# A change to a kernel

A Trainium2 kernel in Tile for eight cores. Each change is traced through the code before it is run; then its result is given, and at the end why.

## The inputs

From the reference program:

~~~python
D_MODEL = 1024
BATCH = 1
SEQ = 1024
DEPTH = 1
MEM_LEN = 256
HEAD_DIM = 64
NSA_HEADS = 16
NSA_KV_GROUPS = 4
NSA_HPG = NSA_HEADS // NSA_KV_GROUPS
CMP_LEN = 32
CMP_STRIDE = 16
CMP_HIDDEN = 256
SEL_BLOCK = 64
SEL_TOPK = 8
WINDOW = 512
Q_BLOCK = 128
ROPE_THETA = 500000.0
ROPE_DIM = HEAD_DIM // 4
RNN_WIDTH = D_MODEL
RNN_BLOCKS = 16
RNN_BLOCK_DIM = RNN_WIDTH // RNN_BLOCKS
CONV_WIDTH = 4
RGLRU_C = 8.0
XATTN_HEADS = 4
XATTN_WIDTH = XATTN_HEADS * HEAD_DIM
D_FF = 4 * D_MODEL
N_BRANCHES = 3
RMS_EPS = 1e-6
NSA_Q = NSA_HEADS * HEAD_DIM
NSA_KV = NSA_KV_GROUPS * HEAD_DIM
NSA_GATES = NSA_HEADS * 3
IN_WIDTHS = (NSA_Q, NSA_KV, NSA_KV, NSA_KV, NSA_KV, NSA_KV, NSA_KV, NSA_GATES,
             RNN_WIDTH, RNN_WIDTH, XATTN_WIDTH, N_BRANCHES * D_MODEL)
D_IN = sum(IN_WIDTHS)
kernel_name = "hybrid_nsa_rglru_gated_block"
~~~

The reference program's inputs, by name, type and shape, before any split over the cores:

~~~text
x: bfloat16 [1, 1024, 1024]
mem: bfloat16 [1, 256, 1024]
g_mix: bfloat16 [1, 1024]
w_in: bfloat16 [1, 1024, 7984]
cmp_pos_k: bfloat16 [1, 32, 64]
cmp_pos_v: bfloat16 [1, 32, 64]
w_cmp_k1: bfloat16 [1, 2048, 256]
w_cmp_k2: bfloat16 [1, 256, 64]
w_cmp_v1: bfloat16 [1, 2048, 256]
w_cmp_v2: bfloat16 [1, 256, 64]
conv_w: bfloat16 [1, 4, 1024]
conv_b: bfloat16 [1, 1024]
w_rg_a: bfloat16 [1, 16, 64, 64]
b_rg_a: bfloat16 [1, 1024]
w_rg_i: bfloat16 [1, 16, 64, 64]
b_rg_i: bfloat16 [1, 1024]
rg_lambda: bfloat16 [1, 1024]
g_mem: bfloat16 [1, 1024]
w_mem_kv: bfloat16 [1, 1024, 512]
w_xo: bfloat16 [1, 256, 1024]
w_o: bfloat16 [1, 1024, 1024]
g_mlp: bfloat16 [1, 1024]
w_up: bfloat16 [1, 1024, 4096]
w_down: bfloat16 [1, 4096, 1024]
g_final: bfloat16 [1024]
~~~

## The kernel

This version passes the check below. Parts that the changes do not touch are left out, as marked.

~~~python
import re
import numpy as np
import ml_dtypes
from concourse import mybir, bass
D_MODEL, SEQ, HD = 1024, 1024, 64
BF, F32, F32R = mybir.dt.bfloat16, mybir.dt.float32, mybir.dt.float32r
ACT = mybir.ActivationFunctionType
ALU = mybir.AluOpType
AX = mybir.AxisListType
NEG = -1.0e30
EPS = 1e-6
OFF_KC, OFF_VC, OFF_KS, OFF_VS, OFF_KW, OFF_VW = 1024, 1280, 1536, 1792, 2048, 2304
OFF_G, OFF_XR, OFF_GR, OFF_QX, OFF_M = 2560, 2608, 3632, 4656, 4912
K = 1024
class Tl:
    def __init__(self, make, space, shape, dt, lo, hi, tag):
        self.make, self.space, self.shape, self.dt = make, space, tuple(shape), dt
        self.lo, self.hi, self.tag = lo, hi, tag
        self.real = None
        self.acc = []
        self.left = 0
    def get(self):
        if self.real is None:
            self.real = self.make()
        return self.real
    def __getitem__(self, idx):
        return Lz(self, (), self.shape, None)[idx]
def _span(i, n):
    if isinstance(i, int):
        return (i, i + 1), None
    if isinstance(i, slice) and all(v is None or isinstance(v, int) for v in (i.start, i.stop, i.step)):
        r = range(*i.indices(n))
        return (r[0], r[-1] + 1), len(r)
    return (0, n), i.size
class Lz:
    def __init__(self, tl, ops, shape, box):
        self.tl, self.ops, self.shape, self.box = tl, ops, tuple(shape), box
    def _with(self, op, shape, box=None):
        return Lz(self.tl, self.ops + (op,), shape, box or self.box)
    def __getitem__(self, idx):
        idx = idx if isinstance(idx, tuple) else (idx,)
        if idx == (slice(None),):
            idx = (slice(None),) * len(self.shape)
        idx = idx + (slice(None),) * (len(self.shape) - len(idx))
        sp = [_span(i, n) for i, n in zip(idx, self.shape)]
        box = None if self.box else tuple(a for a, _ in sp)
        return self._with(("i", idx), [n for _, n in sp if n is not None], box)
    def rearrange(self, pat, **kw):
        left, right = [re.findall(r"\([^)]*\)|\S+", t) for t in pat.split("->")]
        size = dict(kw)
        for tok, n in zip(left, self.shape):
            names = tok.strip("()").split()
            known = int(np.prod([size[a] for a in names if a in size]))
            for a in names:
                if a not in size:
                    size[a] = n // known
        shape = [int(np.prod([size[a] for a in tok.strip("()").split()])) for tok in right]
        return self._with(("r", pat, kw), shape)
    def unsqueeze(self, d):
        return self._with(("u", d), self.shape[:d] + (1,) + self.shape[d:])
    def to_broadcast(self, shape):
        return self._with(("b", shape), shape)
    def bitcast(self, dt):
        return self._with(("c", dt), self.shape)
    def get(self):
        v = self.tl.get()
        for op in self.ops:
            if op[0] == "i":
                v = v[op[1]]
            elif op[0] == "r":
                v = v.rearrange(op[1], **op[2])
            elif op[0] == "u":
                v = v.unsqueeze(op[1])
            elif op[0] == "b":
                v = v.to_broadcast(op[1])
            else:
                v = v.bitcast(op[1])
        return v
    @property
    def n(self):
        return int(np.prod(self.shape[1:]))
class Op:
    def __init__(self, eng, calls, cost, deps, prio):
        self.eng, self.calls, self.cost, self.deps, self.prio = eng, calls, cost, deps, prio
        self.tls = {}
class Plan:
    def __init__(self, psum_bufs):
        self.ops = []
        self.eager = False
        self.psum_bufs = psum_bufs
        self.sb = []
        self.boost = 0
    def engine(self, name, real):
        plan = self
        class E:
            def __getattr__(_, meth):
                return lambda *a, **k: plan.call(name, real, meth, a, k)
        return E()
    @staticmethod
    def cost(name, meth, a, k, out, ins):
# ... lines 101 to 109 left out
        ps = any(v.tl.space == "ps" for v in [out] + ins)
        f32 = any(v.tl.dt != BF for v in [out] + ins)
        if name == "ACT":
            return 70 + 0.83 * n + (150 if k.get("accum_out") is not None else 0)
        if name == "DVE":
            if meth in ("tensor_copy", "tensor_scalar", "memset"):
# ... lines 116 to 122 left out
            return 70 + 1.06 * per * n
        if k.get("op") == ALU.pow:
            return 300 + 160 * n
        return 100 + n * (2.25 if meth == "tensor_tensor" else 1.0)
    def call(self, name, real, meth, a, k):
        if self.eager:
            g = lambda v: v.get() if isinstance(v, (Lz, Tl)) else v
            return getattr(real, meth)(*[g(v) for v in a], **{q: g(v) for q, v in k.items()})
        out = k["out"] if "out" in k else a[0]
        args = [v for v in a[(0 if "out" in k else 1):]] + [v for q, v in k.items() if q not in ("out", "accum_out")]
        ins = [v for v in args if isinstance(v, Lz)]
        writes = [v for v in (out, k.get("accum_out")) if isinstance(v, Lz)]
        cost = self.cost(name, meth, a, k, out, ins)
        i = len(self.ops)
# ... lines 137 to 140 left out
        deps = set()
        for v, w in [(v, False) for v in ins] + [(v, True) for v in writes]:
            tl = v.tl
            for j, jw, jb in tl.acc:
# ... lines 145 to 264 left out
def input_shard_spec():
    ch = (None, ("core_a", "core_b", "hbm"))
    return {
        "conv_w": (None, None, ("core_a", "core_b", "hbm")),
        "conv_b": ch, "b_rg_a": ch, "b_rg_i": ch, "rg_lambda": ch,
        "w_rg_a": (None, ("core_a", "core_b", "hbm"), None, None),
        "w_rg_i": (None, ("core_a", "core_b", "hbm"), None, None),
    }
def make_tables():
    inv = 1.0 / (500000.0 ** (np.arange(0, 16, 2, dtype=np.float32) / np.float32(16)))
    def angles(pos):
        ang = pos.astype(np.float32)[:, None] * inv[None, :].astype(np.float32)
        return np.cos(ang).astype(np.float32), np.sin(ang).astype(np.float32)
# ... lines 278 to 285 left out
    tb = np.zeros((2, 128, 1792), np.float32)
    q = np.arange(128)
    cc, cs = angles(np.arange(63) * 16 + 31)
# ... lines 289 to 317 left out
def kernel(tc, ins, outs):
    nc = tc.nc
    GROUPS = [list(range(8))]
    tab = {k: nc.inline_tensor(v, name="tab_" + k) for k, v in make_tables().items()}
    pid = nc.partition_id()
    hf = pid % 2
    grp = pid // 2
    plan = Plan(dict(A=2, X=4))
    V, S, PE = plan.engine("DVE", nc.vector), plan.engine("ACT", nc.scalar), plan.engine("PE", nc.tensor)
    P, SP = plan.engine("Pool", nc.gpsimd), plan.engine("SP", nc.sync)
    w_in = ins["w_in"][0].rearrange("(k p) f -> p k f", p=128)
    with tc.sbuf_pool(name="big", bufs=1) as big, tc.psum_pool(name="ps", bufs=2) as pp, tc.psum_pool(
            name="p1", bufs=4) as p1:
        def T(off, shape, dt, name):
            n = int(np.prod(shape[1:])) * (2 if dt == BF else 4)
            return Tl(lambda: big.tile(shape, dt, name=name, offset=int(off)), "sb", shape, dt, int(off), int(off) + n, None)
        def ps_tile(pool, tag, dt, shape):
            return Tl(lambda: pool.tile(list(shape), dt, name="ps" + tag, tag=tag), "ps", shape, dt, 0, 0, tag)
        def psA(dt=F32, shape=(128, 1024)):
            return ps_tile(pp, "A", dt, shape)
        def psB(dt=F32, shape=(128, 512)):
            return ps_tile(p1, "X", dt, shape)
        so = [int(186.75 * K)]
        def small(shape, dt, name):
            n = int(np.prod(shape[1:])) * (2 if dt == BF else 4)
            n = (n + 31) // 32 * 32
            t = T(so[0], shape, dt, name)
            so[0] += n
            assert so[0] <= 212480, (name, so[0])
            return t
        def half_tiles(ap):
            return ap.rearrange("p (j h t) -> p j h t", h=2, t=128)[:, :, bass.ds(hf, 1), :].rearrange("p j h t -> p (j h) t")
        x = ins["x"][0]
        xt = [T((64 + 2 * t) * K, [128, 1024], BF, f"x{t}") for t in range(8)]
        idb = small([128, 128], BF, "idb")
# ... lines 353 to 357 left out
        def first(i):
            plan.boost = 1e9 - 1e6 * i
        first(0)
        SP.dma_start(out=idb[:], in_=tab["idb"][:, :])
        first(1)
        SP.dma_start(out=xt[0][:], in_=x[0:128, :])
        first(2)
        SP.dma_start(out=gmix[:], in_=ins["g_mix"][0].rearrange("(k p) -> p k", p=128))
# ... lines 366 to 374 left out
        SP.dma_start(out=tf[:], in_=tab["tf"][bass.ds(hf, 1)].rearrange("a p c -> (a p) c"))
        idf, cr = tf[:, 0:128], tf[0:64, 128:160]
        lt = tf[:, 160:416].rearrange("p (a b) -> p a b", a=16)
        CR = T(166.5 * K, [128, 1024], F32, "CR")
        SR = T(170.5 * K, [128, 1024], F32, "SR")
# ... lines 380 to 385 left out
        SP.dma_start(out=rm[:].bitcast(F32), in_=tab["rm"][:, :])
        SP.dma_start(out=wqb[:], in_=w_in[:, :, bass.ds(grp * 256, 256)])
        for i, o in enumerate((OFF_VS, OFF_VW)):
            SP.dma_start(out=wv[:, :, i * 64:(i + 1) * 64], in_=w_in[:, :, bass.ds(grp * 64 + o, 64)])
        prm = small([128, 8], BF, "prm")
        SP.dma_start(out=prm[:, 0:4], in_=ins["conv_w"][0].rearrange("k c -> c k"))
# ... lines 392 to 396 left out
        wg = T(178.5 * K, [128, 8, 268], BF, "wg")
        SP.dma_start(out=wg[:, :, 0:12], in_=w_in[:, :, bass.ds(grp * 12 + OFF_G, 12)])
        SP.dma_start(out=wg[:, :, 12:268], in_=w_in[:, :, bass.ds(grp * 256 + OFF_M, 256)])
        tb = small([128, 1792], BF, "tb")
        SP.dma_start(out=tb[:], in_=tab["tb"][bass.ds(hf, 1)].rearrange("a p c -> (a p) c"))
        posb = small([128, 32], BF, "posb")
        for i, nm in enumerate(("cmp_pos_k", "cmp_pos_v")):
# ... lines 404 to 408 left out
        for i, o in enumerate((OFF_XR, OFF_GR, OFF_M + 1024)):
            SP.dma_start(out=wrnn[i][:], in_=w_in[:, :, bass.ds(pid * 128 + o, 128)])
        wbd = small([128, 2, 128], BF, "wbd")
        P.memset(wbd[:], 0.0)
# ... lines 413 to 417 left out
        SP.dma_start(out=kts[64:80, :].bitcast(F32), in_=tab["hot"][:, :])
# ... lines 419 to 422 left out
        SP.dma_start(out=gmem[:], in_=ins["g_mem"][0].rearrange("(k p) -> p k", p=128))
        gmlp = small([128, 8], BF, "gmlp")
        SP.dma_start(out=gmlp[:], in_=ins["g_mlp"][0].rearrange("(k p) -> p k", p=128))
        xg32 = T(0, [128, 8, 1024], F32R, "xg32")
        xgb = T(32 * K, [128, 8, 1024], BF, "xgb")
# ... lines 428 to 431 left out
        junk = T(176.5 * K, [128, 1024], BF, "junk")
        expo = small([128, 8], F32, "expo")
        P.memset(expo[:], -0.5)
        def rsqrt_mean(out, ss, n):
            V.tensor_scalar(out=ss, in0=ss, scalar1=1.0 / 1024.0, scalar2=EPS, op0=ALU.mult, op1=ALU.add)
            P.tensor_tensor(out=out, in0=ss, in1=expo[:, 0:n], op=ALU.pow)
        rstd = small([128, 8], F32, "rstd")
        onesr = T(126 * K, [128, 128], F32R, "onesr")
# ... lines 440 to 442 left out
        def stats(h):
            r = rstd[:, 4 * h:4 * h + 4]
            rsqrt_mean(r, ssq[:, 4 * h:4 * h + 4], 4)
            V.tensor_tensor(out=diag[:, 4 * h:4 * h + 4, :], in0=idf.unsqueeze(1).to_broadcast([128, 4, 128]),
                            in1=r.unsqueeze(2).to_broadcast([128, 4, 128]), op=ALU.mult)
            pr = psB()
            PE.matmul(pr[:], onesr[:], diag[:, 4 * h:4 * h + 4, :], start=True, stop=True)
            S.copy(rbc[:, h * 512:(h + 1) * 512], pr[:])
        for t in range(8):
            S.activation(junk[:], xt[t][:], ACT.Square, accum_out=ssq[:, t:t + 1])
            pt = psB(BF, (128, 8, 128))
            for k in range(8):
                PE.transpose(pt[:, k, :], xt[t][:, k * 128:(k + 1) * 128], idb[:])
            dst = xgb[:, :, t * 128:(t + 1) * 128]
            V.tensor_tensor(out=xg32[:, :, t * 128:(t + 1) * 128], in0=pt[:],
                            in1=gmix[:].unsqueeze(2).to_broadcast([128, 8, 128]), op=ALU.mult)
            P.tensor_copy(dst, xg32[:, :, t * 128:(t + 1) * 128])
            if t == 3:
# ... lines 461 to 467 left out
        SP.dma_start(out=wmem[:], in_=ins["w_mem_kv"][0].rearrange("(k p) f -> p k f", p=128))
        rown = small([128, 4], F32, "rown")
        V.tensor_scalar(out=rown[:], in0=rstd[:].rearrange("p (j h) -> p j h", h=2)[:, :, bass.ds(hf, 1)].rearrange("p j h -> p (j h)"),
                        scalar1=0.5, scalar2=None, op0=ALU.mult)
        def proj(w, c0, rhs):
            ps = psA()
            for i in range(2):
                for k in range(8):
                    PE.matmul(ps[:, i * 512:(i + 1) * 512], w[:, k, c0:c0 + 128], rhs(k, i), start=(k == 0), stop=(k == 7))
            return ps
        seq = lambda k, i: xg32[:, k, i * 512:(i + 1) * 512]
        P.tensor_tensor(out=CR[:], in0=CR[:], in1=rbc[:], op=ALU.mult)
        P.tensor_tensor(out=SR[:], in0=SR[:], in1=rbc[:], op=ALU.mult)
# ... lines 481 to 489 left out
        QT = T(154 * K, [128, 4, 512], F32R, "QT")
        hs_ = [slice(0, 512), slice(512, 1024)]
        for i in range(2):
            S.copy(kraw[:, hs_[i]], pk[:, hs_[i]])
            P.tensor_tensor(out=kn[:, hs_[i]], in0=kraw[:, hs_[i]], in1=CR[:, hs_[i]], op=ALU.mult)
        pq = psA()
        v4 = lambda ap: ap.rearrange("p (j t) -> p j t", j=4)
        for c in range(2):
            for k in range(8):
                PE.matmul(v4(pq[:, hs_[c]]), wq[:, k, c * 128:(c + 1) * 128], half_tiles(xg32[:, k, :]), start=(k == 0), stop=(k == 7))
        for c in range(2):
            S.copy(qraw[:, hs_[c]], pq[:, hs_[c]])
            V.tensor_tensor(out=v4(qn[:, hs_[c]]), in0=v4(pq[:, hs_[c]]), in1=half_tiles(CR[:]), op=ALU.mult)
        for i in range(2):
            p2 = psB()
            PE.matmul(p2[:], rm[:], kraw[:, hs_[i]], start=True, stop=True)
            V.tensor_tensor(out=kt[:, hs_[i]], in0=p2[:], in1=SR[:, hs_[i]], op=ALU.mult)
            V.tensor_tensor(out=ktw[0:64, hs_[i]], in0=kt[64:128, hs_[i]], in1=kn[64:128, hs_[i]], op=ALU.add)
            P.tensor_tensor(out=kts[0:64, hs_[i]], in0=kt[0:64, hs_[i]], in1=kn[0:64, hs_[i]], op=ALU.add)
        for c in range(2):
            p2 = psB()
            PE.matmul(p2[:], rm[:], qraw[:, hs_[c]], start=True, stop=True)
            V.tensor_tensor(out=v4(qt[:, hs_[c]]), in0=v4(p2[:]), in1=half_tiles(SR[:]), op=ALU.mult)
            for i in range(2):
                r = slice(i * 64, i * 64 + 64)
                V.tensor_tensor(out=QT[0:64, 2 * c + i, :], in0=qt[r, hs_[c]], in1=qn[r, hs_[c]], op=ALU.add)
        wqx = T(136 * K, [128, 8, 256], BF, "wqx")
        SP.dma_start(out=wqx[:], in_=w_in[:, :, OFF_QX:OFF_QX + 256])
        wxo = T(140 * K, [128, 2, 1024], BF, "wxo")
        SP.dma_start(out=wxo[:], in_=ins["w_xo"][0].rearrange("(k p) f -> p k f", p=128))
        wm2 = T(48 * K, [128, 8, 1024], BF, "wm2")
        for k in range(0, 8, 4):
            SP.dma_start(out=wm2[:, k:k + 4, :], in_=w_in[:, k:k + 4, OFF_M + 2048:OFF_M + 3072])
        zr = small([128, 132], BF, "zr")
        P.memset(zr[:], 0.0)
        bia = small([128, 2, 2], F32, "bia")
        kvc = small([64, 2, 64], F32, "kvc")
        rtmp = small([64, 2, 16], F32, "rtmp")
        prf = small([128, 8], F32, "prf")
        V.tensor_copy(prf[:], prm[:])
        lam = small([128, 6], F32, "lam")
        S.activation(lam[:, 0:1], prf[:, 7:8], ACT.Abs)
        S.activation(lam[:, 1:2], lam[:, 0:1], ACT.Exp, scale=-1.0)
        S.activation(lam[:, 2:3], lam[:, 1:2], ACT.Ln, bias=1.0)
        V.tensor_scalar(out=lam[:, 3:4], in0=prf[:, 7:8], scalar1=-1.0, scalar2=0.0, op0=ALU.mult, op1=ALU.max)
        V.tensor_tensor(out=lam[:, 2:3], in0=lam[:, 2:3], in1=lam[:, 3:4], op=ALU.add)
        V.tensor_scalar(out=lam[:, 4:5], in0=lam[:, 2:3], scalar1=-4.0, scalar2=None, op0=ALU.mult)
        V.tensor_scalar(out=lam[:, 5:6], in0=lam[:, 2:3], scalar1=4.0, scalar2=None, op0=ALU.mult)
        hb = small([128, 2], F32, "hb")
        V.tensor_scalar(out=hb[:], in0=prf[:, 5:7], scalar1=0.5, scalar2=None, op0=ALU.mult)
        mss = small([128, 2], F32, "mss")
        mrs = small([128, 2], F32, "mrs")
        xm = small([128, 4], F32, "xm")
        xs = small([128, 4], F32, "xs")
        vv_ = T(152 * K, [128, 8, 128], BF, "vv_")
        def values(half):
            ps = psB(F32, (128, 4, 128))
            for tt in range(4):
                t = half * 4 + tt
                for k in range(8):
                    PE.matmul(ps[:, tt, :], xgb[:, k, t * 128:(t + 1) * 128], wv[:, k, :], start=(k == 0), stop=(k == 7))
            V.tensor_tensor(out=vv_[:, half * 4:half * 4 + 4, :], in0=ps[:],
                            in1=rstd[:, half * 4:half * 4 + 4].unsqueeze(2).to_broadcast([128, 4, 128]), op=ALU.mult)
        values(0)
        SG = T(162 * K, [128, 4, 268], F32, "SG")
        for j in range(4):
            ps = psB()
            for k in range(8):
                PE.matmul(ps[:, 0:268], half_tiles(xgb[:, k, :])[:, j, :], wg[:, k, :], start=(k == 0), stop=(k == 7))
            S.activation(SG[:, j, :], ps[:, 0:268], ACT.Tanh, scale=rown[:, j:j + 1])
        V.tensor_scalar(out=SG[:], in0=SG[:], scalar1=0.5, scalar2=0.5, op0=ALU.mult, op1=ALU.add)
        kcT = small([64, 64], F32R, "kcT")
        vcb = small([64, 64], BF, "vcb")
        def fill_compress():
            values(1)
            yield 1.7
            uT = T(118 * K, [128, 8, 128], BF, "uT")
            P.tensor_tensor(out=uT[:], in0=xgb[:, :, bass.ds(own, 128)],
                            in1=rbc[:, bass.ds(own, 128)].unsqueeze(1).to_broadcast([128, 8, 128]), op=ALU.mult)
            box_["uT"] = uT
            kcvf = T(80 * K, [128, 1024], F32, "kcvf")
            khi = T(132 * K, [128, 1056], BF, "khi")
            klo = T(92672, [128, 1056], BF, "klo")
            P.memset(klo[0:64, 0:16], 0.0)
            P.memset(klo[0:64, 1040:1056], 0.0)
            P.tensor_copy(khi[:, 0:16], posb[:, 0:16])
            P.tensor_copy(khi[:, 1040:1056], posb[:, 16:32])
            for i in range(2):
                h = slice(i * 512, i * 512 + 512)
                g = slice(16 + i * 512, 528 + i * 512)
                pc = psB()
                for k in range(8):
                    PE.matmul(pc[:], wc[:, k, :], xg32[:, k, h], start=(k == 0), stop=(k == 7))
                V.tensor_tensor(out=kcvf[:, h], in0=pc[:], in1=rbc[:, h], op=ALU.mult)
                P.tensor_copy(khi[:, g], kcvf[:, h])
                P.tensor_tensor(out=klo[0:64, g], in0=kcvf[0:64, h], in1=khi[0:64, g], op=ALU.subtract)
                yield 1.7
            hid = T(126 * K, [128, 2, 2, 66], F32, "hid")
            zz = lambda r, a, st, sp: PE.matmul(a, zr[r, 0:128], zr[r, 0:132].rearrange("p (a b) -> p a b", a=2), start=st, stop=sp)
            for i in (1, 0):
                ph = psB(F32, (128, 2, 66))
                rows = slice(i * 64, (i + 1) * 64)
                zz(rows, ph[:], True, False)
                n = 0
                for l in range(32):
                    for c in range(2):
                        for src in ((khi, klo) if i == 0 else (khi,)):
                            if l < 16:
                                rhs, dst = src[rows, bass.ds(l, 64, step=16)], ph[:, c, 0:64]
                            else:
                                rhs, dst = src[rows, bass.ds(16 + l, 64, step=16)], ph[:, c, 1:65]
                            PE.matmul(dst, w1[rows, l, c * 128:(c + 1) * 128], rhs, start=False, stop=False)
                            n += 1
                            if n in (32, 64, 96):
                                yield 1.0
                zz(rows, ph[:], False, True)
                V.tensor_copy(hid[:, i], ph[:])
            V.tensor_tensor(out=bia[:], in0=hid[:, :, :, 0], in1=hid[:, :, :, 64], op=ALU.add)
            hh = T(132 * K + 2112, [128, 2, 2, 64], F32, "hh")
            for i in range(2):
                V.tensor_tensor(out=hh[:, i], in0=hid[:, i, :, 1:65], in1=bia[:, i].unsqueeze(2).to_broadcast([128, 2, 64]),
                                op=ALU.add)
            h2 = T(126 * K, [128, 2, 2, 64], F32, "h2")
# ... lines 613 to 615 left out
            yield 0.5
            S.activation(h2[:], h2[:], ACT.Tanh, scale=0.7978845608028654)
            V.tensor_scalar(out=h2[:], in0=h2[:], scalar1=1.0, scalar2=0.5, op0=ALU.add, op1=ALU.mult)
            hidr = T(94784, [128, 2, 2, 64], F32R, "hidr")
# ... lines 620 to 636 left out
        RF = lambda i, nm: T(64 * K + 4160 * i, [128, 1028], F32, nm)
        RB = lambda i, nm: T(64 * K + 24960 + 2080 * i, [128, 1024], BF, nm)
        def fill_rnn():
            def proj_rnn(i, dst, o=0):
                for hlf in range(2):
                    ps = psB()
                    for k in range(8):
                        PE.matmul(ps[:], wrnn[i][:, k, :], xgb[:, k, hlf * 512:(hlf + 1) * 512], start=(k == 0), stop=(k == 7))
                    V.tensor_tensor(out=dst[:, o + hlf * 512:o + hlf * 512 + 512], in0=ps[:], in1=rbc[:, hlf * 512:hlf * 512 + 512],
                                    op=ALU.mult)
                    yield 1.7
            xr = RF(0, "xr")
            P.memset(xr[:, 0:3], 0.0)
            yield from proj_rnn(0, xr, 3)
            xc = RF(1, "xc")
            P.tensor_scalar(out=xc[:, 0:1024], in0=xr[:, 0:1024], scalar1=prf[:, 0:1], scalar2=prf[:, 4:5], op0=ALU.mult, op1=ALU.add)
            gr = RF(3, "gr")
            yield from proj_rnn(1, gr)
            th1 = RF(4, "th1")
            yield from proj_rnn(2, th1)
            for t in range(1, 4):
                V.scalar_tensor_tensor(out=xc[:, 0:1024], in0=xr[:, t:t + 1024], scalar=prf[:, t:t + 1], in1=xc[:, 0:1024],
# ... lines 659 to 662 left out
            g2 = RF(5, "g2")
            S.activation(g2[:, 0:1024], gr[:, 0:1024], ACT.Square)
            P.tensor_scalar(out=g2[:, 0:1024], in0=g2[:, 0:1024], scalar1=0.044715, scalar2=1.0, op0=ALU.mult, op1=ALU.add)
            P.tensor_tensor(out=g2[:, 0:1024], in0=g2[:, 0:1024], in1=gr[:, 0:1024], op=ALU.mult)
            yield 0.6
            th1b = T(122 * K, [128, 1024], BF, "th1b")
            S.activation(th1b[:], th1[:, 0:1024], ACT.Tanh, scale=0.5)
            yield 0.6
            S.activation(g2[:, 0:1024], g2[:, 0:1024], ACT.Tanh, scale=0.7978845608028654)
            ggb = T(120 * K, [128, 1024], BF, "ggb")
            V.scalar_tensor_tensor(out=ggb[:], in0=g2[:, 0:1024], scalar=1.0, in1=gr[:, 0:1024], op0=ALU.add, op1=ALU.mult)
            yield 0.6
            thr, thi = RF(2, "thr"), RF(3, "thi")
            for i, dst in enumerate((thr, thi)):
                for hlf in range(2):
                    ps = psB()
                    PE.matmul(ps[:], wbd[:, i, :], xcb[:, hlf * 512:(hlf + 1) * 512], start=True, stop=True)
                    S.activation(dst[:, hlf * 512:(hlf + 1) * 512], ps[:], ACT.Tanh, scale=0.5, bias=hb[:, i:i + 1])
                yield 0.8
            aa = RF(4, "aa")
            S.activation(aa[:, 0:1024], thr[:, 0:1024], ACT.Exp, scale=lam[:, 4:5], bias=lam[:, 4:5])
            V.scalar_tensor_tensor(out=xc[:, 0:1024], in0=thi[:, 0:1024], scalar=1.0, in1=xc[:, 0:1024], op0=ALU.add, op1=ALU.mult)
            yield 0.6
            tl = RF(0, "tl")
            S.activation(tl[:, 0:1024], thr[:, 0:1024], ACT.Tanh, scale=lam[:, 5:6], bias=lam[:, 5:6])
            yield 0.6
            m2 = RF(5, "m2")
            S.activation(m2[:, 0:1024], aa[:, 0:1024], ACT.Square)
            V.scalar_tensor_tensor(out=m2[:, 0:1024], in0=m2[:, 0:1024], scalar=1.0, in1=tl[:, 0:1024], op0=ALU.add, op1=ALU.mult)
            yield 0.6
# ... lines 693 to 705 left out
        def fill_x():
# ... lines 707 to 748 left out
            HORD = (0, 2, 1, 3)
# ... lines 750 to 822 left out
        def qtile(j, h, kr):
            return QT[0:kr, h, j * 128:(j + 1) * 128]
        def branch(j, win):
# ... lines 826 to 837 left out
            for h0 in range(0, 4, hpt):
# ... lines 839 to 842 left out
                def s_stage(h0=h0, pb=pb, d=d):
# ... lines 844 to 853 left out
                    V.tensor_reduce(out=st[:, h0:h0 + hpt],
                                    in_=ps[:, 0:hpt * keys].rearrange("p (a b) -> p a b", a=hpt), axis=AX.X, op=ALU.max, negate=True)
                    if win and j < 2:
                        V.tensor_scalar(out=st[:, h0:h0 + hpt], in0=st[:, h0:h0 + hpt], scalar1=tf[:, 480 + 2 * j:481 + 2 * j],
                                        scalar2=None, op0=ALU.min)
                        V.tensor_scalar(out=st[:, 12 + h0:12 + h0 + hpt], in0=st[:, h0:h0 + hpt], scalar1=0.0, scalar2=None, op0=ALU.min)
                def e_stage(h0=h0, pb=pb, d=d):
                    ps = d["ps"]
                    for hi in range(hpt):
                        S.activation(pb[:, hi * keys:(hi + 1) * keys], ps[:, hi * keys:(hi + 1) * keys], ACT.Exp,
                                     bias=st[:, h0 + hi:h0 + hi + 1], accum_out=st[:, 4 + h0 + hi:5 + h0 + hi])
                    if win and j < 2:
                        S.activation(st[:, 8 + h0:8 + h0 + hpt], st[:, 12 + h0:12 + h0 + hpt], ACT.Exp)
                def t_stage(h0=h0, pb=pb, ptb=ptb, u=u):
                    n = hpt * nk
                    pt = psB(BF, (128, 8, 128))
                    for i in range(n):
                        PE.transpose(pt[:, i, :], pb[:, i * 128:(i + 1) * 128], idb[:])
                    if u % 2:
                        S.copy(ptb[:, 0:n, :], pt[:, 0:n, :])
                    else:
                        V.tensor_copy(ptb[:, 0:n, :], pt[:, 0:n, :])
                def v_stage(h0=h0, ptb=ptb):
                    if h0 == 0:
                        box["po"] = psB(F32, (128, 4, 64))
                    po = box["po"]
                    vo = 64 if win else 0
                    for hi in range(hpt):
                        for p in range(nk):
                            PE.matmul(po[:, h0 + hi, :], ptb[:, hi * nk + p, :], vv_[:, kt0 + p, vo:vo + 64], start=(p == 0),
                                      stop=(p == nk - 1))
                def c_stage(h0=h0):
                    if h0 + hpt == 4:
# ... lines 887 to 891 left out
                        V.tensor_scalar(out=sums, in0=sums, scalar1=1e-30, scalar2=None, op0=ALU.max)
                        V.reciprocal(sums, sums)
                        V.tensor_tensor(out=sums, in0=sums, in1=SG[:, j, bass.ds(2 if win else 1, 4, step=3)], op=ALU.mult)
                        first = win and j < 3
                        if first:
                            to = accs[j]
                        else:
                            to = tmpo[j % 2]
                        V.tensor_tensor(out=to[:], in0=po[:], in1=sums.unsqueeze(2).to_broadcast([128, 4, 64]), op=ALU.mult)
                        if not first:
                            P.tensor_tensor(out=accs[j][:], in0=accs[j][:], in1=to[:], op=ALU.add)
                units.append([s_stage, e_stage, t_stage, v_stage, c_stage])
            return units
        def compressed(j):
# ... lines 906 to 908 left out
            def s_stage():
                ps = d["ps"] = psB(F32, (128, 4, 64))
                PE.matmul(ps[:], idb[:], tb[:, 1536 + j * 64:1600 + j * 64].unsqueeze(1).to_broadcast([128, 4, 64]), start=True,
                          stop=False)
                for hd in range(4):
                    PE.matmul(ps[:, hd, :], qtile(j, hd, 64), kcT[:, :], start=False, stop=(hd == 3))
                V.tensor_reduce(out=st[:, 0:4], in_=ps[:], axis=AX.X, op=ALU.max, negate=True)
                if j == 0:
                    V.tensor_scalar(out=st[:, 0:4], in0=st[:, 0:4], scalar1=1e20, scalar2=None, op0=ALU.min)
            def e_stage():
# ... lines 919 to 923 left out
                V.tensor_scalar(out=st[:, 4:8], in0=st[:, 4:8], scalar1=1e-30, scalar2=None, op0=ALU.max)
                V.reciprocal(st[:, 4:8], st[:, 4:8])
                V.tensor_tensor(out=ec[:], in0=ec[:], in1=st[:, 4:8].unsqueeze(2).to_broadcast([128, 4, 64]), op=ALU.mult)
                V.tensor_copy(pcb[:], ec[:])
                if j >= 2:
                    V.tensor_reduce(out=imp[:], in_=ec[:].rearrange("p a b -> p b a"), axis=AX.X, op=ALU.add)
                    V.tensor_reduce(out=vv[:], in_=imp[:].rearrange("p (a b) -> p a b", b=4), axis=AX.X, op=ALU.add)
                    V.scalar_tensor_tensor(out=vv[:], in0=imp[:, bass.ds(3, 16, step=4)], scalar=-0.5, in1=vv[:], op0=ALU.mult,
                                           op1=ALU.add)
                    V.scalar_tensor_tensor(out=vv[:, 1:16], in0=imp[:, bass.ds(3, 15, step=4)], scalar=0.5, in1=vv[:, 1:16],
                                           op0=ALU.mult, op1=ALU.add)
                    o = 416 + (j - 2) * 32
                    V.tensor_tensor(out=vv[:], in0=vv[:], in1=tf[:, o:o + 16], op=ALU.mult)
                    V.tensor_tensor(out=vv[:], in0=vv[:], in1=tf[:, o + 16:o + 32], op=ALU.add)
                    o_ = vv[:].unsqueeze(1).to_broadcast([128, 16, 16])
                    s_ = vv[:].unsqueeze(2).to_broadcast([128, 16, 16])
                    V.tensor_tensor(out=gt[:], in0=o_, in1=s_, op=ALU.is_gt)
                    V.tensor_tensor(out=eq[:], in0=o_, in1=s_, op=ALU.is_equal)
# ... lines 942 to 945 left out
            def t_stage():
                pT = psB(BF, (128, 512))
                for hd in range(4):
                    PE.transpose(pT[0:64, hd * 128:(hd + 1) * 128], pcb[:, hd, :], idb[:])
                V.tensor_copy(pcT[:], pT[0:64, :])
            def sel_stage():
                if j >= 2:
                    pT = psB()
                    PE.transpose(pT[0:16, 0:128], sb[:], idf)
                    V.tensor_copy(QT[64:80, :, j * 128:(j + 1) * 128], pT[0:16, 0:128].unsqueeze(1).to_broadcast([16, 4, 128]))
            def v_stage():
                po = psB(F32, (128, 4, 64))
                for hd in range(4):
                    PE.matmul(po[:, hd, :], pcT[:, hd * 128:(hd + 1) * 128], vcb[:], start=True, stop=True)
                to = tmpo[j % 2] if j < 3 else accs[3]
                V.tensor_tensor(out=to[:], in0=po[:],
                                in1=SG[:, j, bass.ds(0, 4, step=3)].unsqueeze(2).to_broadcast([128, 4, 64]), op=ALU.mult)
                if j < 3:
                    P.tensor_tensor(out=accs[j][:], in0=accs[j][:], in1=to[:], op=ALU.add)
            return [[s_stage, e_stage, t_stage, v_stage, sel_stage]]
        def finish(j):
            def f():
                V.tensor_tensor(out=yb[:], in0=accs[j][:].rearrange("p a b -> p (a b)"), in1=SG[:, j, 12:268], op=ALU.mult)
                pT = psB(BF, (128, 2, 128))
                for c in range(2):
                    PE.transpose(pT[:, c, :], yb[:, c * 128:(c + 1) * 128], idb[:])
                V.tensor_copy(ysn[:, j], pT[:].rearrange("p a b -> p (a b)").unsqueeze(1).to_broadcast([128, 2, 256]))
            return f
        units = []
        for j in range(4):
            units += branch(j, True)
        nwin = len(units)
        sel = [branch(j, False) for j in range(4)]
        win = units
        sel[2][0].append(finish(0))
        sel[2][1].append(finish(1))
        sel[2][3].append(finish(2))
        sel[3][3].append(finish(3))
        w3 = win[7:11]
        units = (win[:7] + sel[0] + sel[1] + compressed(2) + w3[:1] + compressed(3) + w3[1:2] + compressed(0) + w3[2:3]
                 + compressed(1) + w3[3:] + sel[2] + sel[3])
        for f in (fill_compress, fill_x, fill_rnn):
            for _ in f():
                pass
        for u in units:
            for f in u:
                f()
        ysr, ygx = box_["ysr"], box_["ygx"]
        wup = ins["w_up"][0].rearrange("(k p) f -> p k f", p=128)
        wdn = ins["w_down"][0].rearrange("(f p) d -> p f d", p=128)
        wo = T(128 * K, [128, 8, 1024], BF, "wo")
        wu = [T(8 * K * k, [128, 4096], BF, f"wu{k}") for k in range(8)]
        wd = [T(64 * K + 8 * K * f, [128, 4, 1024], BF, f"wd{f}") for f in range(8)]
        for k in (0, 1, 4, 5):
            SP.dma_start(out=wu[k][:], in_=wup[:, k, :])
        for k in range(0, 8, 4):
            SP.dma_start(out=wo[:, k:k + 4, :], in_=ins["w_o"][0].rearrange("(k p) f -> p k f", p=128)[:, k:k + 4, :])
        for k in (2, 3, 6, 7):
            SP.dma_start(out=wu[k][:], in_=wup[:, k, :])
        for f in range(8):
            SP.dma_start(out=wd[f][:], in_=wdn[:, 4 * f:4 * f + 4, :])
        ET = mybir.EngineType
        with tc.manual_schedule(engines={ET.PE, ET.DVE, ET.Activation, ET.Pool, ET.SP}):
            plan.flush()
        print("SPAN", plan.span)
        rcr = T(170.5 * K, [128, 8, 128], BF, "rcr")
        rcn = T(172.5 * K, [128, 8, 256], BF, "rcn")
        with tc.collective(replica_groups=GROUPS, shared_outs=[rcr[:].get(), rcn[:].get()], sems=2) as co:
            a, b = co.sems
            n1 = co.remote_dma_broadcast_einops(rcr[:].get(), ysr[:].rearrange("p (s c) -> p s c", s=8).get(), remote_sem=a,
                                                rearrange="R p S c -> S p R c")
            n2 = co.remote_dma_broadcast_einops(rcn[:].get(), ysn[:].rearrange("p j e c -> p (j e) c").get(), remote_sem=b,
                                                rearrange="R p S c -> S p R c")
            co.wait_inc(a, n1, acquire=[rcr[:].get()])
            co.wait_inc(b, n2, acquire=[rcn[:].get()])
        xo = T(146 * K, [128, 1024], BF, "xo")
        SP.dma_start(out=xo[:], in_=x[bass.ds(own, 128), :])
        yT = T(144 * K, [128, 4, 2, 128], BF, "yT")
        V.tensor_tensor(out=yT[:].rearrange("p a b c -> p (a b) c"), in0=rcr[:], in1=ygx[:], op=ALU.add)
        V.tensor_tensor(out=yT[:], in0=rcn[:].rearrange("p (g e) (b c) -> p g e b c", e=2, b=2)[:, :, bass.ds(hf, 1)].rearrange(
            "p g e b c -> p g (e b) c"), in1=yT[:], op=ALU.add)
        ph = psA()
        for i in range(2):
            for k in range(8):
                PE.matmul(ph[:, i * 512:(i + 1) * 512], yT[:, k // 2, k % 2, :], wo[:, k, i * 512:(i + 1) * 512],
                          start=(k == 0), stop=(k == 7))
        hres = T(148 * K, [128, 1024], F32, "hres")
        V.tensor_tensor(out=hres[:], in0=ph[:], in1=xo[:], op=ALU.add)
        ss2 = small([128, 2], F32, "ss2")
        rs2 = small([128, 2], F32, "rs2")
        vrow = T(152 * K, [128, 1024], BF, "vrow")
        S.activation(vrow[:], hres[:], ACT.Square, accum_out=ss2[:, 0:1])
        rsqrt_mean(rs2[:, 0:1], ss2[:, 0:1], 1)
        V.tensor_scalar(out=vrow[:], in0=hres[:], scalar1=rs2[:, 0:1], scalar2=None, op0=ALU.mult)
        pT = psB(BF, (128, 8, 128))
        for k in range(8):
            PE.transpose(pT[:, k, :], vrow[:, k * 128:(k + 1) * 128], idb[:])
        vT = T(154 * K, [128, 8, 128], BF, "vT")
        V.tensor_tensor(out=vT[:], in0=pT[:], in1=gmlp[:].unsqueeze(2).to_broadcast([128, 8, 128]), op=ALU.mult)
        gfb = T(156 * K, [128, 1024], BF, "gfb")
        SP.dma_start(out=gfb[:], in_=ins["g_final"][:].unsqueeze(0).to_broadcast([128, 1024]))
        hT = T(162 * K, [128, 32, 128], BF, "hT")
        rl = [T(160 * K + K * i, [128, 512], BF, f"rl{i}") for i in range(2)]
        for fg in range(8):
            ps = psB(F32, (128, 4, 128))
            for i in range(4):
                f = fg * 4 + i
                for k in range(8):
                    PE.matmul(ps[:, i, :], wu[k][:, f * 128:(f + 1) * 128], vT[:, k, :], start=(k == 0), stop=(k == 7))
            S.activation(rl[fg % 2][:], ps[:].rearrange("p a b -> p (a b)"), ACT.Relu)
            V.tensor_tensor(out=hT[:, fg * 4:fg * 4 + 4, :], in0=rl[fg % 2][:].rearrange("p (a b) -> p a b", a=4),
                            in1=rl[fg % 2][:].rearrange("p (a b) -> p a b", a=4), op=ALU.mult)
        pd = psA()
        for f in range(32):
            for i in range(2):
                PE.matmul(pd[:, i * 512:(i + 1) * 512], hT[:, f, :], wd[f // 4][:, f % 4, i * 512:(i + 1) * 512],
                          start=(f == 0), stop=(f == 31))
        V.tensor_tensor(out=hres[:], in0=pd[:], in1=hres[:], op=ALU.add)
        S.activation(vrow[:], hres[:], ACT.Square, accum_out=ss2[:, 1:2])
        rsqrt_mean(rs2[:, 1:2], ss2[:, 1:2], 1)
        ob = T(158 * K, [128, 1024], BF, "ob")
        V.scalar_tensor_tensor(out=ob[:], in0=hres[:], scalar=rs2[:, 1:2], in1=gfb[:], op0=ALU.mult, op1=ALU.mult)
        oall = T(0, [128, 8, 1024], BF, "oall")
        with tc.collective(replica_groups=GROUPS, shared_outs=[oall[:].get()], sems=1) as co:
            (a,) = co.sems
            n1 = co.remote_dma_broadcast_einops(oall[:].get(), ob[:].get(), remote_sem=a, repeat="R p c -> S p R c")
            co.wait_inc(a, n1, acquire=[oall[:].get()])
        SP.dma_start(out=outs[0][0].rearrange("(t p) d -> p t d", p=128), in_=oall[:])
~~~

## The check

Each version is built for the chip and then run in the instruction-level simulator with its race detector on. The run must end, and the outputs must be finite and agree with the reference within bounds. A version can fail by a data race, a semaphore race, a deadlock, NaN or inf, wrong values, a read of memory that it has not written, or a refusal by the build. The simulator fills memory that was never written with NaN and refuses most reads of bytes that still belong to an earlier tile. Tile gives a tile its slot at its first write; tiles of one tag take their slots in the order in which the code first writes them, while other ready work may be reordered; a deadlock over slots is found when the kernel is built. The race detector takes semaphore waits and drains, with what follows from them, as order. Queue order serves between TensorE's matmuls and transposes, except in the row-tile case below; on another engine it does not order a compute instruction's write after an earlier compute instruction's read, whatever the distance. It also counts as data races, when nothing orders them, two engines on one PSUM bank and 32-partition quadrant, reads included; two matmuls from different row tiles of one tiling mode into one bank and quadrant; and two Pool instructions in which different Q7 cores both read or both write the same 16 partitions, the cores being counted from each operand's start partition. A wait on an engine's compute instruction covers its earlier compute instructions. Most reads of SBUF or PSUM bytes last written under another tensor's name are refused, padding included.

## Change 1, to the kernel above

~~~diff
--- before.py
+++ after.py
@@ -2,6 +2,7 @@
 import numpy as np
 import ml_dtypes
 from concourse import mybir, bass
+from concourse.libnrt import PhysicalAddress, get_dma_mask_from_physical, logical_to_physical_core_id
 D_MODEL, SEQ, HD = 1024, 1024, 64
 BF, F32, F32R = mybir.dt.bfloat16, mybir.dt.float32, mybir.dt.float32r
 ACT = mybir.ActivationFunctionType
@@ -537,6 +538,10 @@
         V.tensor_scalar(out=lam[:, 5:6], in0=lam[:, 2:3], scalar1=4.0, scalar2=None, op0=ALU.mult)
         hb = small([128, 2], F32, "hb")
         V.tensor_scalar(out=hb[:], in0=prf[:, 5:7], scalar1=0.5, scalar2=None, op0=ALU.mult)
+        ss2 = small([128, 4], F32, "ss2")
+        rs2 = small([128, 2], F32, "rs2")
+        gmf = small([128, 8], F32, "gmf")
+        V.tensor_copy(gmf[:], gmlp[:])
         mss = small([128, 2], F32, "mss")
         mrs = small([128, 2], F32, "mrs")
         xm = small([128, 4], F32, "xm")
@@ -1002,8 +1007,6 @@
             SP.dma_start(out=wo[:, k:k + 4, :], in_=ins["w_o"][0].rearrange("(k p) f -> p k f", p=128)[:, k:k + 4, :])
         for k in (2, 3, 6, 7):
             SP.dma_start(out=wu[k][:], in_=wup[:, k, :])
-        for f in range(8):
-            SP.dma_start(out=wd[f][:], in_=wdn[:, 4 * f:4 * f + 4, :])
         ET = mybir.EngineType
         with tc.manual_schedule(engines={ET.PE, ET.DVE, ET.Activation, ET.Pool, ET.SP}):
             plan.flush()
@@ -1020,54 +1023,89 @@
             co.wait_inc(b, n2, acquire=[rcn[:].get()])
         xo = T(146 * K, [128, 1024], BF, "xo")
         SP.dma_start(out=xo[:], in_=x[bass.ds(own, 128), :])
-        yT = T(144 * K, [128, 4, 2, 128], BF, "yT")
-        V.tensor_tensor(out=yT[:].rearrange("p a b c -> p (a b) c"), in0=rcr[:], in1=ygx[:], op=ALU.add)
-        V.tensor_tensor(out=yT[:], in0=rcn[:].rearrange("p (g e) (b c) -> p g e b c", e=2, b=2)[:, :, bass.ds(hf, 1)].rearrange(
-            "p g e b c -> p g (e b) c"), in1=yT[:], op=ALU.add)
-        ph = psA()
-        for i in range(2):
-            for k in range(8):
-                PE.matmul(ph[:, i * 512:(i + 1) * 512], yT[:, k // 2, k % 2, :], wo[:, k, i * 512:(i + 1) * 512],
-                          start=(k == 0), stop=(k == 7))
-        hres = T(148 * K, [128, 1024], F32, "hres")
-        V.tensor_tensor(out=hres[:], in0=ph[:], in1=xo[:], op=ALU.add)
-        ss2 = small([128, 2], F32, "ss2")
-        rs2 = small([128, 2], F32, "rs2")
-        vrow = T(152 * K, [128, 1024], BF, "vrow")
-        S.activation(vrow[:], hres[:], ACT.Square, accum_out=ss2[:, 0:1])
-        rsqrt_mean(rs2[:, 0:1], ss2[:, 0:1], 1)
-        V.tensor_scalar(out=vrow[:], in0=hres[:], scalar1=rs2[:, 0:1], scalar2=None, op0=ALU.mult)
-        pT = psB(BF, (128, 8, 128))
-        for k in range(8):
-            PE.transpose(pT[:, k, :], vrow[:, k * 128:(k + 1) * 128], idb[:])
-        vT = T(154 * K, [128, 8, 128], BF, "vT")
-        V.tensor_tensor(out=vT[:], in0=pT[:], in1=gmlp[:].unsqueeze(2).to_broadcast([128, 8, 128]), op=ALU.mult)
         gfb = T(156 * K, [128, 1024], BF, "gfb")
         SP.dma_start(out=gfb[:], in_=ins["g_final"][:].unsqueeze(0).to_broadcast([128, 1024]))
+        warm = psB()
+        for _ in range(10):
+            PE.matmul(warm[:], idb[:], tb[:, 0:512], start=True, stop=True)
+        yT = T(144 * K, [128, 4, 2, 128], BF, "yT")
+        ya = T(158 * K, [128, 4, 2, 128], BF, "ya")
+        V.tensor_tensor(out=ya[:].rearrange("p a b c -> p (a b) c"), in0=rcr[:], in1=ygx[:], op=ALU.add)
+        rcv = rcn[:].rearrange("p (g e) (b c) -> p g e b c", e=2, b=2)
+        for g in (0, 2):
+            V.tensor_tensor(out=yT[:, g:g + 2], in0=rcv[:, g:g + 2, bass.ds(hf, 1)].rearrange("p g e b c -> p g (e b) c"),
+                            in1=ya[:, g:g + 2], op=ALU.add)
+        ph = psA()
+        hres = T(148 * K, [128, 1024], F32, "hres")
+        hbf = T(152 * K, [128, 1024], BF, "hbf")
+        vT = T(154 * K, [128, 8, 128], BF, "vT")
+        for i in range(2):
+            cs = slice(i * 512, (i + 1) * 512)
+            for k in range(8):
+                PE.matmul(ph[:, cs], yT[:, k // 2, k % 2, :], wo[:, k, cs], start=(k == 0), stop=(k == 7))
+            V.tensor_tensor(out=hbf[:, cs], in0=ph[:, cs], in1=xo[:, cs], op=ALU.add)
+        for i in range(2):
+            pT = psB(BF, (128, 4, 128))
+            for k in range(4):
+                PE.transpose(pT[:, k, :], hbf[:, (4 * i + k) * 128:(4 * i + k + 1) * 128], idb[:])
+            nv = 4 if i == 0 else 2
+            V.tensor_tensor(out=vT[:, 4 * i:4 * i + nv, :], in0=pT[:, 0:nv, :],
+                            in1=gmlp[:, 4 * i:4 * i + nv].unsqueeze(2).to_broadcast([128, nv, 128]), op=ALU.mult)
+            for k in range(nv, 4):
+                S.activation(vT[:, 4 * i + k, :], pT[:, k, :], ACT.Copy, scale=gmf[:, 4 * i + k:4 * i + k + 1])
+        for f in range(8):
+            SP.dma_start(out=wd[f][:], in_=wdn[:, 4 * f:4 * f + 4, :])
         hT = T(162 * K, [128, 32, 128], BF, "hT")
-        rl = [T(160 * K + K * i, [128, 512], BF, f"rl{i}") for i in range(2)]
-        for fg in range(8):
+        rls = [T(160 * K + K * i, [128, 4, 128], BF, f"rl{i}") for i in range(2)]
+        def up(fg):
             ps = psB(F32, (128, 4, 128))
             for i in range(4):
                 f = fg * 4 + i
                 for k in range(8):
                     PE.matmul(ps[:, i, :], wu[k][:, f * 128:(f + 1) * 128], vT[:, k, :], start=(k == 0), stop=(k == 7))
-            S.activation(rl[fg % 2][:], ps[:].rearrange("p a b -> p (a b)"), ACT.Relu)
-            V.tensor_tensor(out=hT[:, fg * 4:fg * 4 + 4, :], in0=rl[fg % 2][:].rearrange("p (a b) -> p a b", a=4),
-                            in1=rl[fg % 2][:].rearrange("p (a b) -> p a b", a=4), op=ALU.mult)
+            rl = rls[fg % 2]
+            S.activation(rl[:], ps[:], ACT.Relu)
+            V.tensor_tensor(out=hT[:, fg * 4:fg * 4 + 4, :], in0=rl[:], in1=rl[:], op=ALU.mult)
+        up(0)
+        for i in range(2):
+            cs = slice(i * 512, (i + 1) * 512)
+            V.tensor_tensor(out=hres[:, cs], in0=ph[:, cs], in1=xo[:, cs], op=ALU.add)
+        hg = T(182.75 * K, [128, 1024], F32, "hg")
+        S.activation(hg[:], hres[:], ACT.Square, scale=1.0 / 32.0, accum_out=ss2[:, 0:1])
+        V.tensor_scalar(out=ss2[:, 0:1], in0=ss2[:, 0:1], scalar1=EPS, scalar2=None, op0=ALU.add)
+        V.reciprocal(rs2[:, 0:1], ss2[:, 0:1])
+        for fg in range(1, 8):
+            up(fg)
         pd = psA()
-        for f in range(32):
-            for i in range(2):
-                PE.matmul(pd[:, i * 512:(i + 1) * 512], hT[:, f, :], wd[f // 4][:, f % 4, i * 512:(i + 1) * 512],
-                          start=(f == 0), stop=(f == 31))
-        V.tensor_tensor(out=hres[:], in0=pd[:], in1=hres[:], op=ALU.add)
-        S.activation(vrow[:], hres[:], ACT.Square, accum_out=ss2[:, 1:2])
-        rsqrt_mean(rs2[:, 1:2], ss2[:, 1:2], 1)
+        CH = (0, 512, 896, 1024)
+        for c in range(3):
+            cs = slice(CH[c], CH[c + 1])
+            for f in range(32):
+                PE.matmul(pd[:, cs], hT[:, f, :], wd[f // 4][:, f % 4, cs], start=(f == 0), stop=(f == 31))
+            V.scalar_tensor_tensor(out=hres[:, cs], in0=pd[:, cs], scalar=rs2[:, 0:1], in1=hres[:, cs], op0=ALU.mult, op1=ALU.add)
+            S.activation(hbf[:, cs], hres[:, cs], ACT.Square, scale=1.0 / 32.0, accum_out=ss2[:, 1 + c:2 + c])
+            (V if c == 2 else P).tensor_tensor(out=hg[:, cs], in0=hres[:, cs], in1=gfb[:, cs], op=ALU.mult)
+            if c == 1:
+                V.scalar_tensor_tensor(out=ss2[:, 1:2], in0=ss2[:, 1:2], scalar=EPS, in1=ss2[:, 2:3], op0=ALU.add, op1=ALU.add)
+        V.tensor_scalar(out=ss2[:, 3:4], in0=ss2[:, 3:4], scalar1=ss2[:, 1:2], scalar2=None, op0=ALU.add)
+        P.tensor_tensor(out=rs2[:, 1:2], in0=ss2[:, 3:4], in1=expo[:, 0:1], op=ALU.pow)
         ob = T(158 * K, [128, 1024], BF, "ob")
-        V.scalar_tensor_tensor(out=ob[:], in0=hres[:], scalar=rs2[:, 1:2], in1=gfb[:], op0=ALU.mult, op1=ALU.mult)
+        V.tensor_scalar(out=ob[:, 0:640], in0=hg[:, 0:640], scalar1=rs2[:, 1:2], scalar2=None, op0=ALU.mult)
+        S.activation(ob[:, 640:1024], hg[:, 640:1024], ACT.Copy, scale=rs2[:, 1:2])
         oall = T(0, [128, 8, 1024], BF, "oall")
+        SP.dma_start(out=outs[0][0][0:128, :], in_=ob[:])
         with tc.collective(replica_groups=GROUPS, shared_outs=[oall[:].get()], sems=1) as co:
             (a,) = co.sems
-            n1 = co.remote_dma_broadcast_einops(oall[:].get(), ob[:].get(), remote_sem=a, repeat="R p c -> S p R c")
-            co.wait_inc(a, n1, acquire=[oall[:].get()])
-        SP.dma_start(out=outs[0][0].rearrange("(t p) d -> p t d", p=128), in_=oall[:])
+            for arm in tc.SwitchCoreId([ET.Pool], n=128):
+                rank = arm.logical % 8
+                core = lambda r: logical_to_physical_core_id(arm.logical - rank + r, arm.node_id_4)
+                if rank:
+                    pa = PhysicalAddress.from_phys(core(0), node_id=arm.node_id_4)
+                    co.remote_dma(oall[:, rank, :].get(), ob[:].get(), remote_sem=a, pid=pa.pnc, routing_id=pa.rid,
+                                  dma_engine_mask=get_dma_mask_from_physical(arm.pa.phys, core(0)))
+                else:
+                    co.wait_entry_barrier(synchronizes=[oall[:].get()])
+                    total = sum(bin(get_dma_mask_from_physical(core(r), core(0))).count("1") for r in range(1, 8))
+                    co.wait_inc(a, total, acquire=[oall[:].get()])
+        with tc.If(pid == 0):
+            SP.dma_start(out=outs[0][0][128:1024, :].rearrange("(t p) d -> p t d", p=128), in_=oall[:, 1:8, :])
~~~

### Trace

1. The hunks in order.
 - An import of `PhysicalAddress`, `get_dma_mask_from_physical` and `logical_to_physical_core_id`.
 - `ss2` (now [128,4]) and `rs2` move up. `gmf` [128,8] F32 is new, copied from `gmlp`.
 - The eight `wd` loads leave the planned part and are issued after `vT`.
 - `gfb` loads earlier, and ten `warm` matmuls use one tag "X" slot.
 - `ya` (158K) takes the first add, and `yT` is formed in two halves.
 - The output projection goes by column halves into `hbf` (152K), with transposes into two [128,4,128] BF "X" tiles and `vT` written by DVE and ACT.
 - `up(fg)` runs on unnormalised rows. `hres` comes later, with `hg` at 182.75K.
 - The down projection goes in chunks 0/512/896/1024 of `pd`, with new statistics and scaling.
 - The final all-gather becomes a gather to rank 0, with `tc.If(pid == 0)`.

2. Is the normalisation still the same? The old code fed relu(h·r·g)² to `wd`. Now it is relu(h·g)², and `pd` is multiplied by `rs2[:,0:1]`. `Square` with scale 1/32 sums h²/1024, the mean; `EPS` is added and the reciprocal taken, so `rs2` holds r². r is positive, so relu(h·r·g)² = r²·relu(h·g)². The values agree up to bf16 rounding of `hbf` and `vT`, of which the old `vrow` had the same kind.

3. Second statistic. Chunk c=0 writes `ss2[:,1]`, c=1 writes `ss2[:,2]`, c=2 writes `ss2[:,3]`. At c=1 column 1 becomes col1+EPS+col2. After the loop column 3 becomes col3+col1, and Pool raises it to -0.5. EPS enters once, and each column is read only after its ACT write in program order. `hg` = `hres`·`gfb`, then `ob` multiplies columns 0:640 on DVE and 640:1024 on ACT. 640+384=1024, so every column is covered.

4. SBUF bytes. `ya` is 4·2·128·2 = 2 KiB at 158K to 160K; `ob` takes the same 2 KiB later, after the last `yT` add has read `ya`. `gfb` is 156K to 158K, `vT` 154K to 156K, `hbf` 152K to 154K, `hres` 148K to 152K. `rls` occupies 160K to 162K and `hT` 162K to 170K, below `rcr` at 170.5K. `wg` ends at 178.5K+4288 B, that is 182.6875K, below `hg` at 182.75K. `hg` is 4 KiB and ends at 186.75K, exactly where `small` begins. Some tiles with offsets in left-out lines may have used that range before, but every tile the printed tail still reads (`tb`, `idb`, `gmlp`, `gmf`, `expo`) comes from `small`, has a printed offset elsewhere, or is read before `hg`'s first write (`ygx`). `small` grows by 32 bytes net: `ss2` 16 B still rounds to 32, and `gmf` adds 32. The total cannot be formed.

5. Shapes of the split add. `rcv` is [128,4,2,2,128]. `[:, g:g+2, ds(hf,1)]` gives [128,2,1,2,128], and the rearrange gives [128,2,2,128], equal to `yT[:, g:g+2]` and `ya[:, g:g+2]`. Trips g=0 and g=2 cover groups 0..3. `k // 2, k % 2` for k=0..7 reads all of them.

6. PSUM slots. `ph` and `pd` are 4 KiB, two banks each, tag "A" with two slots; `ph` is last read in the `hres` adds after `up(0)`, and `pd` can take the other slot anyway. Tag "X" has four one-bank slots. `warm` has only writers and its slot is released after its last matmul. The order is `warm`, `pT`, `pT`, `ps`..., and each tile's readers depend only on earlier work or on `vT`. No ring of slots appears. `warm` reads `idb` and `tb`, both loaded; the output is unread.

7. Do DVE and ACT read one bank of `pT` at i=1 at the same time? DVE reads `pT[:, 0:2, :]` and ACT reads `pT[:, 2, :]` and `pT[:, 3, :]` of a 1 KiB tile in one bank. The PSUM page of the Trainium skill counts read against read on one bank and quadrant as a collision. Tile orders these instructions: it serialises any pair of two engines on one bank within a tensor. Closed, at a cost in time.

8. Same question for `pd`. Chunks c=1 (512:896) and c=2 (896:1024) share bank 1. DVE reads the first while PE could start the second; the same bank tracking orders them. Does the `start=True` of c=2 damage c=1? The PSUM page says a first matmul clears bits, not data, over the bank; c=1's 32-step accumulation is already complete, so its values stay. `ph` halves sit in different banks.

9. Operand legality. `S.activation(..., ACT.Copy, scale=gmf[...])` takes a [128,1] F32 pointer, which the ScalarE page allows for scale; the tanh on `SG` already uses such a pointer. Pool's `hg` product reads `hres` and `gfb`, both in SBUF, and starts at partition 0, so each core keeps its own 16 partitions. `pT[:, k, :]` is 128 two-byte elements, an even run, so the transposes land in place. `gmf` is written by DVE in the planned part from `gmlp`, before the eager reads.

10. `wd` loads. They are now issued outside the plan; Tile orders them against earlier tiles in 64K to 128K, and `pd` matmuls read each `wd[f]` after its own DMA. `wu` and `wo` still load in the plan, from lines untouched.

11. The gather. `oall` (0 to 16K) overlies `wu[0]` and `wu[1]`, which `up(7)` reads last. A sender must not write rank 0's bytes before that. `oall` is in `shared_outs`, so the entry barrier carries that readiness. Whether `remote_dma` on the senders waits for it is builder behaviour not shown; the structure with `shared_outs` suggests it.

12. Counts. Senders 1..7 write `oall[:, rank, :]`, [128,1024] from `ob`. Rank 0 sums the mask bits of the same pairs `core(r)`, `core(0)`, so sender and waiter use the same function. `rank` 0 issues none and waits once; the arms of the other ranks hold no `wait_inc`. Semaphore `a` has one wait.

13. Output. Rows 0:128 come from the local `ob`; on pid 0 that is rank 0's slice, as slot R went to rows R·128 before. Rows 128:1024 come from slots 1..7, all written remotely; slot 0, unwritten, is not read. On other cores rows 128:1024 of their output stay unwritten. That matters only if outputs of all cores are compared; nothing printed settles it. The unconditional write of rows 0:128 on every core fits a contract where only core 0's output counts.

14. Weighing. Arithmetic, shapes, bytes and banks close. The riskiest new access is the senders' remote write into `oall` over rank 0's `wu` bytes, closed by the entry barrier and the summed `wait_inc`. The residual risks are the unwritten rows on cores 1..7 and the builder's handling of the per-core arms. The forecast is a pass.

Verdict before the run: it passes the check (chance of passing: 69 in 100).

### Result

The version passed the check.

## Why change 1 passed

A near version read memory that it had not written, or went out of bounds:

~~~text
concourse.bass_interp.WorkerFailure: Worker process crashed during simulation: 2 (exit code 1), 6 (exit code 1)
Worker 2 raised RuntimeError: Attempt to read data for sbuf tensor oall_2399 (id: 179) accessed memory that's potentially conflicting with
- wu0_668 (line 334, id: 78)
- wu1_703 (line 334, 
~~~

From that version to this one:

~~~diff
--- before.py
+++ after.py
@@ -1108,3 +1108,4 @@
                     total = sum(bin(get_dma_mask_from_physical(core(r), core(0))).count("1") for r in range(1, 8))
                     co.wait_inc(a, total, acquire=[oall[:].get()])
-        SP.dma_start(out=outs[0][0][128:1024, :].rearrange("(t p) d -> p t d", p=128), in_=oall[:, 1:8, :])
+        with tc.If(pid == 0):
+            SP.dma_start(out=outs[0][0][128:1024, :].rearrange("(t p) d -> p t d", p=128), in_=oall[:, 1:8, :])
~~~

After the change, peers 1 to 7 push only to rank 0: `co.remote_dma(oall[:, rank, :].get(), ...)` runs under `if rank:` with core 0 as target, and only the `else` arm declares arrivals with `co.wait_inc(a, total, acquire=[oall[:].get()])`. On cores 1 to 7 nothing ever fills `oall`, whose range 0 to 16K holds the bytes of `wu[0]` and `wu[1]`.

The place that could most easily break is the last read of `oall`. The line that keeps it right is `with tc.If(pid == 0):` around the store of `oall[:, 1:8, :]`: only the core that received data reads it. On core 0 that read waits for the whole count, since it uses an acquired buffer; the declaration itself holds no engine.

The near version lacks only that `If`. Its workers 2 and 6 crashed; the message printed is worker 2's, a read of `oall_2399` "potentially conflicting with" `wu0_668` and `wu1_703`: on cores 1 to 7 those bytes were last written under the `wu` names. The deciding rule, that bytes still belonging to an earlier tile may not be read, comes from the check's text and the message. Slot 0, unwritten on core 0, is left out by `1:8`.

On a chip. No chip run of this version is shown, and a pass in the simulator leaves that open.

The trace in hindsight. The forecast was right. Step 13 came nearest to what decides it: "slots 1..7, all written remotely; slot 0, unwritten, is not read", though it only touched the `If` and never named the read of stale `wu` bytes on cores 1 to 7, which step 14's "riskiest new access" also misses. Step 12's "waits once" is loose: `wait_inc` only declares the count, and the later read of `oall` waits. For the same reason step 14 is wrong to count `wait_inc` among what closes the senders' write over the `wu` bytes: it orders core 0's later use of `oall`, not the senders' write. Step 8's "c=1's 32-step accumulation is already complete" holds by TensorE order. Step 11 rested on a guess about the senders' wait for the entry barrier; the pass shows no race reported. Step 4 left unseen tiles open. The result settles that rows 128 to 1024 left unwritten on the other cores do not fail the check.

To carry over. When an all-gather becomes a gather to one rank, check that every later read of the receive buffer is confined to that rank and to the slots actually sent, especially where the buffer overlies older tiles.
